# A change to a kernel

A Trainium2 kernel in Tile. Each change is traced through the code before it is run; then its result is given, and at the end why.

## The inputs

From the reference program:

~~~python
D_MODEL = 1024
BATCH = 1
SEQ = 256
DEPTH = 2
GRID_W = 64
CTX_LEN = 256
HEAD_DIM = 64
MIX_HEADS = D_MODEL // HEAD_DIM
A_Q_HEADS = MIX_HEADS // 2
A_KV_HEADS = A_Q_HEADS // 4
B_Q_HEADS = MIX_HEADS - A_Q_HEADS
B_KV_HEADS = B_Q_HEADS // 4
WINDOW = 128
BLOCK = 128
NA_ROWS = 8
NA_COLS = 16
NA_QCOLS = 16
NA_KCOLS = NA_QCOLS + NA_COLS
C_HEADS = D_MODEL // (2 * HEAD_DIM)
C_V_DIM = 2 * HEAD_DIM
D_FF = 4 * D_MODEL
ROPE_THETA = 10000.0
EPS = 1e-6
A_QW = A_Q_HEADS * HEAD_DIM
A_KVW = A_KV_HEADS * HEAD_DIM
B_QW = B_Q_HEADS * HEAD_DIM
B_KVW = B_KV_HEADS * HEAD_DIM
EVEN_WIDTHS = (A_QW, A_KVW, A_KVW, B_QW, B_KVW, B_KVW)
EVEN_IN = A_QW + 2 * A_KVW + B_QW + 2 * B_KVW
EVEN_OUT = A_QW + B_QW
C_QKW = C_HEADS * 2 * HEAD_DIM
C_VW = C_HEADS * C_V_DIM
ODD_IN = 2 * C_QKW + C_VW
MLA_HEADS = D_MODEL // 2 // HEAD_DIM
MLA_NOPE = 64
MLA_ROPE = 32
MLA_QK = MLA_NOPE + MLA_ROPE
MLA_V = HEAD_DIM
Q_LORA = 3 * D_MODEL // 8
KV_LORA = D_MODEL // 4
Q_BLOCK = 128
def setup_inputs(seed=0):
    out = dict(first_inputs(seed))
    for name, value in second_inputs(seed + 1).items():
        if name != "x":
            out[name + "_2"] = value
    return out
def setup_inputs(seed=0):
    import zlib
    import numpy as np
    out = dict(_drawn_inputs(seed))
    spreads = {}
    factors = {'norm1_g': 3.989,
     'a_sink': 8.0,
     'b_rpb': 8.0,
     'lam_q1': 8.0,
     'subln_g': 3.911,
     'attn_norm_2': 4.921,
     'g_cq_2': 8.0,
     'g_ckv_2': 8.0,
     'g_mla_q_2': 8.0,
     'g_mla_k_2': 8.0,
     'g_dil_q_2': 8.0,
     'g_dil_k_2': 8.0,
     'ffn_norm_2': 2.846,
     'conv_b_2': 5.841}
    for name, (base, spread) in spreads.items():
        noise = np.random.default_rng([zlib.crc32(name.encode()), seed]).standard_normal(out[name].shape)
        drawn = base * np.exp(spread * noise) if base else spread * noise
        out[name] = jnp.asarray(drawn.astype(out[name].dtype))
    for name, factor in factors.items():
        out[name] = (out[name] * factor).astype(out[name].dtype)
    return out
~~~

## The kernel

This version passes the check below. Parts that the changes do not touch are left out, as marked.

~~~python
import math
import numpy as np
import concourse.bass as bass
import concourse.tile as tile
from concourse import mybir
F32 = mybir.dt.float32
F32R = mybir.dt.float32r
BF16 = mybir.dt.bfloat16
I32 = mybir.dt.int32
AF = mybir.ActivationFunctionType
OP = mybir.AluOpType
AX = mybir.AxisListType
PSUM = bass.MemoryType.PSUM
DRAM = bass.MemoryType.DRAM
P = 128
D = 1024
NT = 256
KD = D // P
# ... lines 19 to 21 left out
EPS = 1e-6
# ... lines 23 to 25 left out
MLA_SCALE = 96 ** -0.5
# ... lines 27 to 31 left out
def shape_constants():
    p = np.arange(P)[:, None]
    parts = {}
# ... lines 35 to 50 left out
    where, at = {}, 0
# ... lines 52 to 58 left out
             + ((rel % 16 == 0) & (np.abs(rel) <= 1024)))
    logc = np.where(count > 0, -np.log(np.maximum(count, 1)), BIG)
# ... lines 61 to 66 stand in the diff
        self.n = 0
        self.flip = 0
    def name(self, s):
        self.n += 1
        return f"{s}_{self.n}"
    def unit(self, tag, shape=(P, 512), dtype=F32):
        t = self.pu.tile([P, 512], dtype, tag=tag, name=self.name(tag), bufs=self.bufs[tag])
        if len(shape) == 3:
            return t[:, :shape[1] * shape[2]].rearrange("p (a b) -> p a b", a=shape[1])
        return t[:, :shape[1]]
    def ps(self, tag):
        return self.pp.tile([P, 512], F32, tag=tag, name=self.name(tag), bufs=self.banks[tag])
    def small(self, w, dtype=F32):
        return self.psm.tile([P, 8], dtype, tag="sm", name=self.name("sm"))[:, :w]
    def load(self, src, shape):
        _, k, c = shape
        t = self.pw.tile([P, 2048], F32, tag="raw", name=self.name("raw"))
# ... lines 84 to 86 left out
    def weights(self, src, k, c):
        nc = self.nc
        raw, rt = self.load(src, (P, k, c))
        res = []
# ... lines 91 to 99 left out
    def weights_cols(self, src):
        raw, _ = self.load(src, (P, KD, 256))
        res = []
        for f in range(2):
            hi, lo = (v.rearrange("p (k c) -> p k c", k=KD) for v in self.hilo())
            self.split(raw[:, :, f * P:(f + 1) * P], hi, lo)
            res.append((hi, lo))
        return res
    def hilo(self):
        return (self.ph.tile([P, 1024], F32R, tag="hi", name=self.name("hi")),
                self.pl.tile([P, 1024], F32R, tag="lo", name=self.name("lo")))
    def mm3(self, out, lhs, rhs, first, last):
        (lh, ll), (rh, rl) = lhs, rhs
        mm = self.nc.tensor.matmul
        mm(out, lh, rh, start=first, stop=False)
        mm(out, lh, rl, start=False, stop=False)
        mm(out, ll, rh, start=False, stop=last)
    def setup(self):
# ... lines 118 to 124 left out
        self.ident = self.c["ident"]
        va = self.unit("e")
        self.va_rows = {}
        at = 0
# ... lines 129 to 145 left out
        self.cx = [self.pc.tile([P, D], F32, name=f"cx{t}") for t in range(2)]
# ... lines 147 to 149 left out
        ps = self.ps("t")
        nc.tensor.transpose(ps[:, :at], va[:at, :P], self.ident[:at, :at])
        self.va = self.pc.tile([P, P], F32, name="va")
        nc.vector.tensor_copy(self.va[:, :at], ps[:, :at])
        self.mhalf = self.pc.tile([P, 8], F32, name="mhalf")
# ... lines 155 to 157 left out
        cc = self.va[:, 0:16]
        e = self.unit("e")[:, :16]
        nc.scalar.activation(e, cc, AF.Exp, scale=-1.0)
# ... lines 161 to 171 left out
        self.ada = {}
        self.gate = {}
    def col(self, name, k):
        a = self.va_rows[name] + k
        return self.va[:, a:a + 1]
    def rsqrt(self, out, ss, n):
        w = out.shape[1]
        t = self.small(w)
        self.nc.vector.tensor_scalar(t, ss, 1.0 / n, EPS, op0=OP.mult, op1=OP.add)
        self.nc.gpsimd.tensor_tensor(out, t, self.mhalf[:, :w], op=OP.pow)
    def ada_chunk(self, layer, j, bank="y"):
        nc, i = self.nc, self.i
# ... lines 184 to 190 stand in the diff
        for k in range(8):
            g = k % 4
# ... lines 193 to 197 left out
        kind, half = divmod(j, 2)
        if kind in (2, 5):
            for s in range(2):
# ... lines 201 to 206 left out
                self.gate[layer, kind, s, half] = g
            return
        pt = self.ps(bank)
        for q in range(4):
            nc.tensor.transpose(pt[:, q * P:(q + 1) * P], ev[:, q * P:(q + 1) * P], self.ident)
        if half == 0:
            self.ada[layer, kind] = self.pc.tile([P, 8, 2], F32, name=self.name("ada"))
# ... lines 214 to 269 stand in the diff
        if gate is None:
            nc.vector.tensor_tensor(dst[:, cols], ps, dst[:, cols], op=OP.add)
            return
# ... lines 273 to 279 stand in the diff
            for s, dst in streams:
                for t in range(2):
                    ts = slice(t * P, t * P + P)
                    ps = self.ps("y")
                    for k in range(KD):
# ... lines 285 to 312 stand in the diff
                return (ps, (aT[f][0][:, ts], aT[f][1][:, ts]), (wd[f][0][:, c], wd[f][1][:, c]))
            if g < ng - 1:
                for f in range(4):
                    for t in range(2):
                        for h in range(2):
                            self.mm3(*down(y[t][h], f, t, h), g == 0 and f == 0, False)
            else:
                for t in range(2):
                    for h in range(2):
# ... lines 322 to 327 stand in the diff
                        ps = self.ps("t")
                        for f in range(4):
                            self.mm3(*down(ps, f, 2 + t, h), f == 0, f == 3)
# ... lines 331 to 337 stand in the diff
        cos = self.c["rcos"].rearrange("p (t c) -> p t c", t=2)[:, t, None, :].to_broadcast([P, nh, 64])
        sin = self.c["rsin"].rearrange("p (t g r c) -> p t g r c", t=2, g=2, r=2)[:, t]
        s4 = ps.rearrange("p (h g r c) -> p h g r c", g=2, r=2, c=16)
        u = self.unit("e")[:, :nh * 64]
        u4 = u.rearrange("p (h g r c) -> p h g r c", g=2, r=2, c=16)
        nc.vector.tensor_tensor(dst.rearrange("p (h c) -> p h c", c=64), ps.rearrange("p (h c) -> p h c", c=64), cos,
                                op=OP.mult)
        for g in range(2):
            for r in range(2):
                nc.vector.tensor_tensor(u4[:, :, g, r, :], s4[:, :, g, 1 - r, :],
                                        sin[:, g, r, None, :].to_broadcast([P, nh, 16]), op=OP.mult)
        nc.gpsimd.tensor_tensor(dst, dst, u, op=OP.add)
    def split_T(self, srcs, scale=None, rows=P, tag="qk"):
        nc = self.nc
        ps = self.ps("t")
        n = len(srcs) * P
        if n > 256:
            hi, lo = self.unit(tag, dtype=F32R), self.unit(tag, dtype=F32R)
        else:
            u = self.unit(tag, (P, 2, 256), F32R)
            hi, lo = u[:, 0], u[:, 1]
        for t, s in enumerate(srcs):
            nc.tensor.transpose(ps[:rows, t * P:(t + 1) * P], s, self.ident)
        self.split(ps[:rows, :n], hi[:rows, :n], lo[:rows, :n], scale)
        return hi[:rows, :n], lo[:rows, :n]
    def split(self, src, hi, lo, scale=None):
        nc = self.nc
        if scale is None:
            nc.scalar.activation(hi, src, AF.Copy)
            nc.vector.tensor_tensor(lo, src, hi.bitcast(F32), op=OP.subtract)
        else:
            nc.scalar.activation(hi, src, AF.Copy, scale=scale)
            nc.vector.scalar_tensor_tensor(lo, src, scale, hi.bitcast(F32), op0=OP.mult, op1=OP.subtract)
# ... lines 371 to 373 left out
        mm(ps, qh[qs], kh[ks], start=True, stop=False)
        mm(ps, qh[qs], kl[ks], start=False, stop=False)
        mm(ps, ql[qs], kh[ks], start=False, stop=True)
    def biased(self, dst, ps, bias, off, m, nk, init=BIG):
# ... lines 378 to 382 left out
        self.nc.vector.tensor_tensor_reduce(dst, ps, b, 1.0, init, op0=OP.add, op1=OP.min, accum_out=m)
    def exp(self, dst, src, m, d):
        self.nc.scalar.activation(dst, src, AF.Exp, bias=m, scale=-1.0, accum_out=d)
    def with_sink(self, m, d, sink):
        t = self.small(m.shape[1])
        self.nc.scalar.activation(t, m, AF.Exp, bias=sink)
# ... lines 389 to 391 left out
        ps = self.ps("t")
        for k, b in enumerate(blocks):
            nc.tensor.transpose(ps[:, k * P:(k + 1) * P], b, self.ident)
        pt = self.unit("pt")
# ... lines 396 to 398 left out
    def square_unit(self, q, k, rows, ks, bias=None, sink=None, scale=None):
        nc = self.nc
        ps = self.ps("s")
        p3 = ps.rearrange("p (t k) -> p t k", t=2)
# ... lines 403 to 420 left out
    def long_unit(self, q, k, rows, qt, bias, sink=None):
        nc = self.nc
        ps = self.ps("s")
# ... lines 424 to 434 left out
        for kt in range(nk):
# ... lines 436 to 439 left out
    def even_bias(self, h):
        nc = self.nc
        full = self.pbias.tile([P, 640], F32, tag="bias", name=self.name("bias"))
        nc.gpsimd.memset(full[:, 384:], 0.0)
        raw = full[:, :384].rearrange("p (m c) -> p m c", m=6)
# ... lines 445 to 449 left out
        mask = self.c["nmask"][:, None, :].to_broadcast([P, 6, 64])
        nc.vector.scalar_tensor_tensor(raw, raw, -1.0, mask, op0=OP.mult, op1=OP.add)
# ... lines 452 to 462 stand in the diff
        sink = self.pc.tile([P, 2, 8], F32, name="sink")
        s = i["a_sink"]
        nc.scalar.dma_start(sink[:, 0, :], bass.AP(tensor=s.tensor, offset=s.offset, ap=[[0, P], [1, 8]]))
# ... lines 466 to 472 stand in the diff
                elif t < 2 and c == 1:
                    self.rope1(u[:, :P], ps[:, :P], t, 2)
                    nc.scalar.activation(u[:, P:], ps[:, P:], AF.Copy)
                else:
                    nc.scalar.activation(u, ps, AF.Copy)
# ... lines 478 to 481 left out
        kT, qT, bias = {}, {}, {}
        def prep(n):
            part, hp = divmod(n, 4)
            q0, k0 = (0, 512) if part == 0 else (768, 1280)
            if hp % 2 == 0:
                g = hp // 2
                ks = []
                for t in range(4):
                    u = self.yp.tile([P, 128], F32, tag="kd", name=self.name("kd"), bufs=4).rearrange("p (a b) -> p a b", a=2)
                    nc.gpsimd.tensor_copy(u, cols(t, k0 + g * 64, k0 + g * 64 + 64)[:, None, :].to_broadcast([P, 2, 64]))
                    ks.append(u.rearrange("p a b -> p (a b)"))
                kT[part, g] = self.split_T(ks, tag="kT")
            qT[n] = self.split_T([cols(t, q0 + hp * P, q0 + hp * P + P) for t in range(4)], -MIX_SCALE)
            if part == 1:
                bias[n] = [self.even_bias(hp * 2 + half) for half in range(2)]
        oT = [[], []]
        def heads(n):
# ... lines 499 to 512 left out
            hi, lo = self.unit("xT", (P, 2, 256), F32R), self.unit("xT", (P, 2, 256), F32R)
# ... lines 514 to 519 left out
        fill = {1: ((0, 6),), 2: ((0, 7), (0, 8)), 3: ((0, 9), (0, 4)), 4: ((0, 5), (1, 2)), 5: ((1, 3), (1, 0)), 6: ((1, 1),)}
        for n in range(8):
            if n == 3:
                chunk(2)
            if n < 7:
                prep(n + 1)
# ... lines 526 to 544 stand in the diff
        e = self.small(2)
        nc.vector.tensor_reduce(e, pr, axis=AX.X, op=OP.add)
        nc.scalar.activation(e, e, AF.Exp)
        self.nlam = self.pc.tile([P, 1], F32, name="nlam")
        nc.vector.tensor_tensor(self.nlam, e[:, 1:2], e[:, 0:1], op=OP.subtract)
        nc.vector.tensor_scalar(self.nlam, self.nlam, -LAM_INIT, None, op0=OP.add)
# ... lines 551 to 571 stand in the diff
            u = qk[g]
            qT[h] = self.split_T([u[t][:, 0, c] for t in range(2)], -MIX_SCALE)
            kT[h] = self.split_T([u[0][:, 1, c], u[1][:, 1, c], u[2][:, 0, c], u[2][:, 1, c]], tag="kT")
        po = {}
        def head(h):
            g, c = h // 2, slice(h % 2 * P, h % 2 * P + P)
            if h % 2 == 0:
                po[g] = self.ps("o")
            p3 = po[g].rearrange("p (t c) -> p t c", t=2)
# ... lines 581 to 600 left out
        def finish(g):
            sq, ss, r = self.unit("e"), self.small(4), self.small(4)
            p3 = po[g].rearrange("p (n c) -> p n c", n=4)
# ... lines 604 to 614 left out
            hi, lo = self.unit("xT", (P, 2, 256), F32R), self.unit("xT", (P, 2, 256), F32R)
# ... lines 616 to 619 left out
        for h in range(8):
            if h % 2 == 0 and h < 6:
                group(h // 2 + 1)
            if h < 7:
                prep(h + 1)
            head(h)
            if 1 < h < 5:
                self.ada_chunk(1, 2 * h)
# ... lines 628 to 670 stand in the diff
        magic = 1.5 * 2.0 ** 23
        nc.vector.tensor_scalar(n, ang, float(np.float32(1 / (2 * math.pi))), magic, op0=OP.mult, op1=OP.add)
        nc.vector.tensor_scalar(n, n, -magic, None, op0=OP.add)
# ... lines 674 to 685 left out
        nc.vector.tensor_scalar(ab, ab, -1.0, math.pi / 2, op0=OP.mult, op1=OP.add)
# ... lines 687 to 689 left out
        self.msin = self.pc.tile([P, 2, 2, 16], F32, name="msin")
        a3, b3 = ang.rearrange("p (t c) -> p t c", t=2), ab.rearrange("p (t c) -> p t c", t=2)
# ... lines 692 to 705 stand in the diff
        s = scr[:]
        rows = self.pdram.tile([P, 4096], F32, name="rows")
# ... lines 708 to 712 left out
        raw = self.pbias.tile([P, 640], F32, tag="bias", name=self.name("bias"))[:, :384]
        s = self.rows[:]
        nc.scalar.dma_start(raw, bass.AP(tensor=s.tensor, offset=s.offset + h * 512 + P, ap=[[4095, P], [1, 384]]))
        return raw
    def head_norm(self, dst, src, nh, w, eng=None):
        nc = self.nc
        sq, ss, r = self.unit("e"), self.small(nh), self.small(nh)
        s3 = sq[:, :nh * w].rearrange("p (h c) -> p h c", h=nh)
        nc.scalar.activation(s3, src, AF.Square)
        nc.vector.tensor_reduce(ss, s3, axis=AX.X, op=OP.add)
        self.rsqrt(r, ss, w)
        nc.vector.tensor_tensor(dst, src, r[:, :, None].to_broadcast([P, nh, w]), op=OP.mult)
# ... lines 725 to 731 left out
        nc.vector.tensor_tensor(dst, src, cos, op=OP.mult)
        nc.vector.tensor_tensor(dst, dst, u.rearrange("p h r c -> p h (r c)"), op=OP.add)
    def dense_heads(self, items, vs, bias=(None, None)):
        po = self.ps("o")
        pts = [self.square_unit(q, k, rows, slice(0, 256), b) for (q, k, rows), b in zip(items, bias)]
        self.values(po[:, :256], pts, vs, 256)
        hl = self.unit("xT", (P, 2, 256), F32R)
        self.split(po[:, :256], hl[:, 0], hl[:, 1])
# ... lines 740 to 763 stand in the diff
                ss, r = self.lss[t], self.small(2)
                u = self.unit("e")
                nc.scalar.activation(u[:, :384], cq[:, :384], AF.Square, accum_out=ss[:, 0:1])
                nc.scalar.activation(u[:, :256], ckv[:, :256], AF.Square, accum_out=ss[:, 1:2])
                nc.scalar.activation(u[:, :32], ckv[:, 256:288], AF.Square, accum_out=ss[:, 2:3])
                self.rsqrt(r[:, 0:1], ss[:, 0:1], 384)
# ... lines 770 to 777 left out
        def latents_T():
            for k in range(5):
                g = self.col("g_cq_2", l * 3 + k) if k < 3 else self.col("g_ckv_2", l * 2 + k - 3)
                a = k * P if k < 3 else (k - 3) * P
                cT.append(self.split_T([u[k // 3][:, a:a + P] for u in lat], g, tag="gate"))
        def latent_heads(grp):
# ... lines 784 to 786 left out
            qn, kn, kv = [], [], []
            for t in range(2):
                ts = slice(t * P, t * P + P)
                pq = self.ps("y")
                for k in range(3):
                    self.mm3(pq[:, :384], (cT[k][0][:, ts], cT[k][1][:, ts]), wq[k], k == 0, k == 2)
# ... lines 793 to 827 stand in the diff
                h0 = n % 2 * 2
                qT[n] = [self.split_T([u[:, h0 + half, :] for u in qn], rows=96) for half in range(2)]
                kT[n] = [self.split_T([u[:, h0 + half, :] for u in kn], rows=96, tag="kT") for half in range(2)]
        def heads(n):
# ... lines 832 to 864 stand in the diff
        for g in range(ng):
            c0 = g * 256
            us = [self.weights_cols(wu[:, o + c0:o + c0 + 256]) for o in (0, FF2)]
            aT = []
            for f in range(2):
                ps = self.ps("st"[f])
                p3 = ps.rearrange("p (a b) -> p a b", a=2)
                t = self.unit("e", (P, 2, 256))
                for a in range(2):
                    wh, wl = us[a][f]
                    for k in range(KD):
                        self.mm3(p3[:, a], (wh[:, k], wl[:, k]), (his[k], los[k]), k == 0, k == KD - 1)
                    cc = l * 44 + a * NFF2 + g * 2 + f
                    vb = self.vb
# ... lines 879 to 889 left out
            ws = self.weights(wd[c0:c0 + 256, :], 2, D)
# ... lines 891 to 893 left out
            if g < ng - 1:
                for f in range(2):
                    for t in range(2):
                        for h in range(2):
                            self.mm3(*down(f, t, h), g == 0 and f == 0, False)
            else:
                for t in range(2):
                    for h in range(2):
# ... lines 902 to 907 stand in the diff
        self.bufs = {"xT": 16, "A": 12, "qk": 4, "kT": 4, "e": 4, "pt": 2, "gate": 6}
        with (tc.tile_pool(name="pc", bufs=1) as self.pc, tc.tile_pool(name="pr", bufs=1) as self.pr,
              tc.tile_pool(name="pw", bufs=3) as self.pw, tc.tile_pool(name="ph", bufs=6) as self.ph,
              tc.tile_pool(name="pl", bufs=6) as self.pl, tc.tile_pool(name="psm", bufs=32) as self.psm,
              tc.tile_pool(name="yp", bufs=2) as self.yp, tc.tile_pool(name="pp", bufs=8, space=PSUM) as self.pp,
              tc.tile_pool(name="pdram", bufs=1, space=DRAM) as self.pdram,
              tc.tile_pool(name="pbias", bufs=3) as self.pbias, tc.tile_pool(name="pu", bufs=1) as self.pu):
            self.whole = stages > 1
            self.setup()
            self.even_layer()
            if stages > 1:
# ... lines 919 to 926 stand in the diff
        'g_mla_k_2', 'g_dil_q_2', 'g_dil_k_2', 'w_out_2', 'ffn_norm_2', 'w_up_2', 'conv_w_2', 'conv_b_2', 'w_down_2']
def build(nc, inputs, stages=5):
    arrays, aps = {}, {}
    given = {n: np.ascontiguousarray(inputs[n]) for n in _INS}
    given["const_a"], given["const_b"] = CONST_A, CONST_B
# ... lines 932 to 945 left out
~~~

## The check

Each version is built for the chip and then run in the instruction-level simulator with its race detector on. The run must end, and the outputs must be finite and agree with the reference within bounds. A version can fail by a data race, a semaphore race, a deadlock, NaN or inf, wrong values, a read of memory that it has not written, or a refusal by the build. The simulator fills memory that was never written with NaN and refuses most reads of bytes that still belong to an earlier tile. Tile gives a tile its slot at its first write; tiles of one tag take their slots in the order in which the code first writes them, while other ready work may be reordered; a deadlock over slots is found when the kernel is built.

## Change 1, to the kernel above

~~~diff
--- before.py
+++ after.py
@@ -61,6 +61,55 @@
     b = np.concatenate([hot, np.broadcast_to(logc[None, :], (32, 512))], axis=1)
     return np.ascontiguousarray(a, np.float32), where, np.ascontiguousarray(b, np.float32)
 CONST_A, WHERE_A, CONST_B = shape_constants()
+ALL = ((0, 0), (0, 1), (1, 0), (1, 1))
+LATENT = ALL[:2]
+class Features:
+    def __init__(self, net, scale, bias=None, joint=False, tag=lambda n: "xT"):
+        self.net, self.scale, self.bias, self.joint, self.tag = net, scale, bias, joint, tag
+        self.slots, self.r = {}, {}
+    def parts(self, s):
+        s = 0 if self.joint else s
+        if s not in self.slots:
+            nt = 512 if self.joint else 256
+            per = 512 // nt
+            his, los = [], []
+            for n in range(KD // per):
+                hi, lo = (self.net.unit(self.tag(2 * n + q), dtype=F32R) for q in range(2))
+                his += [hi[:, q * nt:(q + 1) * nt] for q in range(per)]
+                los += [lo[:, q * nt:(q + 1) * nt] for q in range(per)]
+            self.slots[s] = his, los
+        return self.slots[s]
+    def columns(self, s, t):
+        a = (s * 256 if self.joint else 0) + t * P
+        return slice(a, a + P)
+    def tile(self, s, t, k):
+        his, los = self.parts(s)
+        c = self.columns(s, t)
+        return his[k][:, c], los[k][:, c]
+    def fill(self, s, t, src, r=None, halves=(0, 1)):
+        net, nc = self.net, self.net.nc
+        if r is not None:
+            self.r[s, t] = r
+        if (s, t) not in self.r:
+            self.r[s, t] = net.rms(src)
+        r = self.r[s, t]
+        for h in halves:
+            u = net.unit("qk")
+            nc.vector.tensor_scalar(u, src[h], r, D ** 0.5, op0=OP.mult, op1=OP.mult)
+            ps = net.ps("t")
+            for q in range(4):
+                nc.tensor.transpose(ps[:, q * P:(q + 1) * P], u[:, q * P:(q + 1) * P], net.ident)
+            for q in range(4):
+                k, v = h * 4 + q, ps[:, q * P:(q + 1) * P]
+                hi, lo = self.tile(s, t, k)
+                if self.bias is None:
+                    net.split(v, hi, lo, self.scale(k, s))
+                else:
+                    y = net.yp.tile([P, 256], F32, tag="y", name=net.name("y"))[:, :P]
+                    nc.scalar.activation(y, v, AF.Identity, scale=self.scale(k, s), bias=self.bias(k, s))
+                    net.split(y, hi, lo)
+def halves(x):
+    return x[:, :512], x[:, 512:]
 class Net:
     def __init__(self, tc, ins, out):
         self.tc, self.nc, self.i, self.out = tc, tc.nc, ins, out
@@ -184,7 +233,7 @@
         ps = self.ps(bank)
         t = self.ph.tile([P, 1024], F32, tag="hi", name=self.name("ev"))
         ev, b = t[:, :512], t[:1, 512:]
-        nc.sync.dma_start(b, i["ada_b"][layer:layer + 1, j * 512:(j + 1) * 512])
+        nc.scalar.dma_start(b, i["ada_b"][layer:layer + 1, j * 512:(j + 1) * 512])
         raws = [self.load(i["ada_w"][layer, h * 512:(h + 1) * 512, j * 512:(j + 1) * 512], (P, 4, 512))[0]
                 for h in range(2)]
         bg = j % 4
@@ -214,56 +263,32 @@
         t = self.ada[layer, kind]
         nc.vector.tensor_reduce(t[:, half * 4:half * 4 + 4, :],
                                 pt.rearrange("p (q g m) -> p q m g", q=4, g=4)[:, :, 0:2, :], axis=AX.X, op=OP.add)
-        if kind in (1, 4) and half == 1:
-            a = self.va_rows["norm1_g" if kind == 1 else "norm2_g"] + layer * 8
-            g = self.va[:, a:a + 8]
+        if kind in (1, 4):
+            a = self.va_rows["norm1_g" if kind == 1 else "norm2_g"] + layer * 8 + half * 4
+            g, t = self.va[:, a:a + 4], t[:, half * 4:half * 4 + 4, :]
             nc.vector.tensor_scalar(t, t, 1.0, None, op0=OP.add)
-            nc.vector.tensor_tensor(t, t, g[:, :, None].to_broadcast([P, 8, 2]), op=OP.mult)
-    def rms(self, src, scratch):
-        ss, r = self.small(1), self.small(1)
-        self.nc.scalar.activation(scratch.bitcast(BF16), src, AF.Square, accum_out=ss)
-        self.rsqrt(r, ss, D)
+            nc.vector.tensor_tensor(t, t, g[:, :, None].to_broadcast([P, 4, 2]), op=OP.mult)
+    def ada_column(self, layer, kind):
+        return lambda k, s: self.ada[layer, kind][:, k, s:s + 1]
+    def sum_squares(self, halves):
+        ss, u = self.small(2), self.unit("pt")
+        for h, v in enumerate(halves):
+            self.nc.scalar.activation(u[:, h * 256:h * 256 + 256].bitcast(BF16), v, AF.Square, accum_out=ss[:, h:h + 1])
+        return ss
+    def rms(self, halves):
+        ss, r = self.sum_squares(halves), self.small(1)
+        self.nc.vector.tensor_scalar(r, ss[:, 0:1], D * EPS, ss[:, 1:2], op0=OP.add, op1=OP.add)
+        self.nc.gpsimd.tensor_tensor(r, r, self.mhalf[:, :1], op=OP.pow)
         return r
-    def to_features(self, srcs, scale, bias=None):
-        nc = self.nc
-        nt = len(srcs) * P
-        per = 512 // nt
-        tiles = [self.unit("qk") for _ in srcs]
-        rs = [self.rms(t, u) for t, u in zip(srcs, tiles)]
-        his, los = [], []
-        for k in range(KD):
-            if k % 4 == 0:
-                if k:
-                    tiles = [self.unit("qk") for _ in srcs]
-                for t, r, u in zip(srcs, rs, tiles):
-                    nc.vector.tensor_scalar(u, t[:, k * P:k * P + 512], r, None, op0=OP.mult)
-            if k % per == 0:
-                ps, hi, lo = self.ps("t"), self.unit("xT", dtype=F32R), self.unit("xT", dtype=F32R)
-            o = (k % per) * nt
-            for t, u in enumerate(tiles):
-                nc.tensor.transpose(ps[:, o + t * P:o + (t + 1) * P], u[:, (k % 4) * P:(k % 4 + 1) * P], self.ident)
-            for s in range(len(srcs) // 2):
-                sl = slice(o + s * 256, o + s * 256 + 256)
-                if bias is None:
-                    self.split(ps[:, sl], hi[:, sl], lo[:, sl], scale(k, s))
-                else:
-                    y = self.yp.tile([P, 256], F32, tag="y", name=self.name("y"))
-                    nc.vector.tensor_scalar(y, ps[:, sl], scale(k, s), bias(k, s), op0=OP.mult, op1=OP.add)
-                    self.split(y, hi[:, sl], lo[:, sl])
-            his.append(hi[:, o:o + nt])
-            los.append(lo[:, o:o + nt])
-        return his, los
     def project(self, xT, toks, w, c0, c1):
-        his, los = xT
         n = c1 - c0
         step = 2048 // n // 2 * 2
         ws = [v for k in range(0, KD, step)
               for v in self.weights(w[k * P:min(k + step, KD) * P, c0:c1], min(step, KD - k), n)]
-        for t in toks:
-            s = slice(t * P, (t + 1) * P)
+        for s, t in toks:
             ps = self.ps("y")
             for k in range(KD):
-                self.mm3(ps[:, :n], (his[k][:, s], los[k][:, s]), ws[k], k == 0, k == KD - 1)
+                self.mm3(ps[:, :n], xT.tile(s, t, k), ws[k], k == 0, k == KD - 1)
             yield ps
     def add_gated(self, dst, cols, ps, gate):
         nc = self.nc
@@ -273,7 +298,7 @@
         t = self.unit("e")
         nc.vector.tensor_tensor(t, ps, gate, op=OP.mult)
         nc.vector.tensor_tensor(dst[:, cols], dst[:, cols], t, op=OP.add)
-    def out_proj(self, oT, streams, w, gates):
+    def out_proj(self, oT, streams, w, gates, done):
         for h in range(2):
             c = slice(h * 512, h * 512 + 512)
             ws = [v for q in range(2) for v in self.weights(w[q * 512:(q + 1) * 512, c], 4, 512)]
@@ -285,28 +310,32 @@
                         oh, ol = oT[s][k]
                         self.mm3(ps, (oh[:, ts], ol[:, ts]), ws[k], k == 0, k == KD - 1)
                     self.add_gated(dst[t], c, ps, gates(s, h))
-    def mlp(self, layer, xT, nt, gates, filler=lambda g: None):
-        nc = self.nc
-        his, los = xT
+                    if h == 1:
+                        done(s, t)
+    def mlp(self, layer, xT, nt, gates, done, tag="A", filler=lambda g: None):
+        nc = self.nc
+        his, los = xT.parts(0)
         w1, w2 = self.i["mlp_w1"][layer], self.i["mlp_w2"][layer]
         y = [[self.ps("yo"[h]) for h in range(2)] for _ in range(2)]
         ng = FF // 512
         for g in range(ng):
             c0 = g * 512
             aT = []
-            for f in range(4):
-                if f % 2 == 0:
-                    wu = self.weights_cols(w1[:, c0 + f * P:c0 + f * P + 256])
-                ps = self.ps("s" if nt == 512 else "st"[f % 2])
-                wh, wl = wu[f % 2]
-                for k in range(KD):
-                    self.mm3(ps[:, :nt], (wh[:, k], wl[:, k]), (his[k], los[k]), k == 0, k == KD - 1)
-                r, ah, al = self.unit("e"), self.unit("A", dtype=F32R), self.unit("A", dtype=F32R)
-                nc.scalar.activation(r[:, :nt], ps[:, :nt], AF.Relu)
-                nc.scalar.activation(ah[:, :nt], r[:, :nt], AF.Square)
-                nc.vector.scalar_tensor_tensor(r[:, :nt], ps[:, :nt], 0.0, r[:, :nt], op0=OP.max, op1=OP.mult)
-                nc.vector.tensor_tensor(al[:, :nt], r[:, :nt], ah[:, :nt].bitcast(F32), op=OP.subtract)
-                aT.append((ah, al))
+            for f in range(0, 4, 2):
+                wu = self.weights_cols(w1[:, c0 + f * P:c0 + f * P + 256])
+                pss = [self.ps("s" if nt == 512 else "st"[j]) for j in range(2)]
+                parts = (slice(0, 256), slice(256, 512)) if g == 0 and f == 0 and nt == 512 else (slice(0, nt),)
+                for c in parts:
+                    for (wh, wl), ps in zip(wu, pss):
+                        for k in range(KD):
+                            self.mm3(ps[:, c], (wh[:, k], wl[:, k]), (his[k][:, c], los[k][:, c]), k == 0, k == KD - 1)
+                for ps in pss:
+                    r, ah, al = self.unit("e"), self.unit(tag, dtype=F32R), self.unit(tag, dtype=F32R)
+                    nc.scalar.activation(r[:, :nt], ps[:, :nt], AF.Relu)
+                    nc.scalar.activation(ah[:, :nt], r[:, :nt], AF.Square)
+                    nc.vector.scalar_tensor_tensor(r[:, :nt], ps[:, :nt], 0.0, r[:, :nt], op0=OP.max, op1=OP.mult)
+                    nc.vector.tensor_tensor(al[:, :nt], r[:, :nt], ah[:, :nt].bitcast(F32), op=OP.subtract)
+                    aT.append((ah, al))
             wd = [w for q in range(2) for w in self.weights(w2[c0 + q * 256:c0 + (q + 1) * 256, :], 2, D)]
             def down(ps, f, t, h):
                 ts, c = slice(t * P, t * P + P), slice(h * 512, h * 512 + 512)
@@ -322,6 +351,7 @@
                         for f in range(4):
                             self.mm3(*down(y[t][h], f, t, h), False, f == 3)
                         self.add_gated(self.x[t], slice(h * 512, h * 512 + 512), y[t][h], gates(0, h))
+                    done(0, t)
             if nt == 512:
                 for t in range(2):
                     for h in range(2):
@@ -331,7 +361,9 @@
                         u = self.unit("e")
                         c = slice(h * 512, h * 512 + 512)
                         nc.vector.tensor_tensor(u, ps, gates(1, h), op=OP.mult)
-                        nc.gpsimd.tensor_tensor(self.cx[t][:, c], self.cx[t][:, c], u, op=OP.add)
+                        (nc.vector if g == ng - 1 else nc.gpsimd).tensor_tensor(self.cx[t][:, c], self.cx[t][:, c], u, op=OP.add)
+                    if g == ng - 1:
+                        done(1, t)
             filler(g)
     def rope1(self, dst, ps, t, nh):
         nc = self.nc
@@ -452,11 +484,15 @@
         return full
     def even_layer(self):
         nc, i = self.nc, self.i
-        for j in (2, 3, 0, 1):
-            self.ada_chunk(0, j)
         w = i["even_w_in"][0]
-        sc, sh = self.ada[0, 1], self.ada[0, 0]
-        xT = self.to_features(self.x + self.cx, lambda k, s: sc[:, k, s:s + 1], lambda k, s: sh[:, k, s:s + 1])
+        sc, sh = self.ada_column(0, 1), self.ada_column(0, 0)
+        xT = Features(self, sc, sh, joint=True)
+        for h in range(2):
+            self.ada_chunk(0, 2 + h)
+            self.ada_chunk(0, h)
+            for s, src in enumerate((self.x, self.cx)):
+                for t in range(2):
+                    xT.fill(s, t, halves(src[t]), halves=(h,))
         self.rpb = self.pdram.tile([64, 3720], F32, name="rpb")
         r = i["b_rpb"]
         nc.scalar.dma_start(self.rpb, bass.AP(tensor=r.tensor, offset=r.offset, ap=[[0, 64], [1, 3720]]))
@@ -466,7 +502,7 @@
         nc.vector.tensor_scalar(sink[:, 1, :], sink[:, 0, :], -1.0, None, op0=OP.mult)
         qkv = [[None] * 3 for _ in range(4)]
         def chunk(c):
-            for t, ps in enumerate(self.project(xT, range(4), w, c * 512, c * 512 + 512)):
+            for t, ps in enumerate(self.project(xT, ALL, w, c * 512, c * 512 + 512)):
                 u = self.unit("A")
                 if t < 2 and c == 0:
                     self.rope1(u, ps, t, 8)
@@ -526,19 +562,26 @@
             heads(n)
             for l, j in fill.get(n, ()):
                 self.ada_chunk(l, j)
-        self.out_proj(oT, ((0, self.x), (1, self.cx)), i["even_w_out"][0], lambda s, h: self.gate[0, 2, s, h])
+        xT = Features(self, self.ada_column(0, 4), self.ada_column(0, 3), joint=True, tag=lambda n: "A" if n < 12 else "kT")
+        res = (self.x, self.cx)
+        self.out_proj(oT, ((0, self.x), (1, self.cx)), i["even_w_out"][0], lambda s, h: self.gate[0, 2, s, h],
+                      lambda s, t: xT.fill(s, t, halves(res[s][t])))
         for j in (10, 11):
             self.ada_chunk(0, j)
-        sc2, sh2 = self.ada[0, 4], self.ada[0, 3]
-        xT = self.to_features(self.x + self.cx, lambda k, s: sc2[:, k, s:s + 1], lambda k, s: sh2[:, k, s:s + 1])
+        self.odd_xT = Features(self, self.ada_column(1, 1), self.ada_column(1, 0))
+        setup = self.second_setup()
         self.mlp(0, xT, 512, lambda s, h: self.gate[0, 5, s, h],
-                 lambda g: (self.second_setup(), self.lam()) if g == 1 and self.whole else None)
-    def lam(self):
+                 (lambda s, t: self.odd_xT.fill(s, t, halves(res[s][t]))) if self.whole else lambda s, t: None, "xT",
+                 lambda g: next(setup, None) if self.whole else None)
+    def lam_load(self):
         nc, i = self.nc, self.i
         t = self.unit("kT")
         for n, name in enumerate(("lam_q1", "lam_k1", "lam_q2", "lam_k2")):
             s = i[name]
             nc.scalar.dma_start(t[:, n * 64:n * 64 + 64], bass.AP(tensor=s.tensor, offset=s.offset, ap=[[0, P], [1, 64]]))
+        return t
+    def lam(self, t):
+        nc = self.nc
         v = t[:, :256].rearrange("p (m two c) -> p m two c", m=2, two=2)
         pr = t[:, 256:384].rearrange("p (m c) -> p m c", m=2)
         nc.vector.tensor_tensor(pr, v[:, :, 0, :], v[:, :, 1, :], op=OP.mult)
@@ -551,21 +594,20 @@
     def odd_layer(self):
         nc, i = self.nc, self.i
         w = i["odd_w_in"][0]
-        sc, sh = self.ada[1, 1], self.ada[1, 0]
-        xT = self.to_features(self.x + self.cx, lambda k, s: sc[:, k, s:s + 1], lambda k, s: sh[:, k, s:s + 1])
+        xT = self.odd_xT
         qk, vs, qT, kT, oT = {}, {}, {}, {}, []
         def group(g):
             c = g * 256
             qk[g] = [self.unit("A", (P, 2, 256)) for _ in range(3)]
             vs[g] = [self.unit("A", (P, 2, 256)) for _ in range(2)]
-            for t, ps in enumerate(self.project(xT, range(4), w, 1024 + c, 1024 + c + 256)):
+            for t, ps in enumerate(self.project(xT, LATENT, w, c, c + 256)):
+                self.rope1(qk[g][t][:, 0], ps[:, :256], t, 4)
+            for t, ps in enumerate(self.project(xT, ALL, w, 1024 + c, 1024 + c + 256)):
                 if t < 2:
                     self.rope1(qk[g][t][:, 1], ps[:, :256], t, 4)
                 else:
                     nc.scalar.activation(qk[g][2][:, t - 2], ps[:, :256], AF.Copy)
-            for t, ps in enumerate(self.project(xT, range(2), w, c, c + 256)):
-                self.rope1(qk[g][t][:, 0], ps[:, :256], t, 4)
-            for t, ps in enumerate(self.project(xT, range(4), w, 2048 + c, 2048 + c + 256)):
+            for t, ps in enumerate(self.project(xT, ALL, w, 2048 + c, 2048 + c + 256)):
                 nc.scalar.activation(vs[g][t // 2][:, t % 2], ps[:, :256], AF.Copy)
         def prep(h):
             g, c = h // 2, slice(h % 2 * P, h % 2 * P + P)
@@ -628,43 +670,65 @@
                 self.ada_chunk(1, 2 * h + 1)
         for j in (10, 11):
             self.ada_chunk(1, j)
-        self.out_proj([oT], ((0, self.x),), i["odd_w_out"][0], lambda s, h: self.gate[1, 2, s, h])
-        sc2, sh2 = self.ada[1, 4], self.ada[1, 3]
-        xT = self.to_features(self.x, lambda k, s: sc2[:, k, s:s + 1], lambda k, s: sh2[:, k, s:s + 1])
-        self.mlp(1, xT, 256, lambda s, h: self.gate[1, 5, s, h])
-        fg = [self.unit("A") for _ in range(3)]
+        xT = Features(self, self.ada_column(1, 4), self.ada_column(1, 3))
+        self.out_proj([oT], ((0, self.x),), i["odd_w_out"][0], lambda s, h: self.gate[1, 2, s, h],
+                      lambda s, t: xT.fill(0, t, halves(self.x[t])))
+        fg = [self.unit("kT") for _ in range(2)]
         f = i["final_g"]
         for h in range(2):
             nc.scalar.dma_start(fg[h], bass.AP(tensor=f.tensor, offset=f.offset + h * 512, ap=[[0, P], [1, 512]]))
-        for t in range(2):
-            r = self.rms(self.x[t], fg[2])
+        self.second_xT = self.second_features("attn_norm_2", 0)
+        def done(s, t):
+            src = halves(self.x[t])
+            ss = self.sum_squares(src)
+            v = [self.unit("gate") for _ in range(2)]
             for h in range(2):
-                c = slice(h * 512, h * 512 + 512)
-                nc.vector.scalar_tensor_tensor(self.x[t][:, c], self.x[t][:, c], r, fg[h], op0=OP.mult, op1=OP.mult)
+                nc.vector.tensor_tensor(v[h], src[h], fg[h], op=OP.mult)
+            sv = self.sum_squares(v)
+            r = self.small(2)
+            nc.vector.tensor_scalar(r[:, 0:1], ss[:, 0:1], D * EPS, ss[:, 1:2], op0=OP.add, op1=OP.add)
+            nc.vector.tensor_scalar(r[:, 1:2], r[:, 0:1], EPS, sv[:, 0:1], op0=OP.mult, op1=OP.add)
+            nc.vector.tensor_tensor(r[:, 1:2], r[:, 1:2], sv[:, 1:2], op=OP.add)
+            nc.gpsimd.tensor_tensor(r, r, self.mhalf[:, :2], op=OP.pow)
+            self.second_xT.fill(0, t, v, r=r[:, 1:2])
+            for h in range(2):
+                nc.gpsimd.tensor_scalar(src[h], v[h], r[:, 0:1], D ** 0.5, op0=OP.mult, op1=OP.mult)
+        self.mlp(1, xT, 256, lambda s, h: self.gate[1, 5, s, h], done)
+    def second_features(self, norm, l):
+        return Features(self, lambda k, s: self.col(norm, l * 8 + k))
     def second_setup(self):
         nc, i = self.nc, self.i
         self.vb = self.pc.tile([P, 4, 88], F32, name="vb")
-        ps = self.ps("t")
-        for n in range(4):
-            u = self.unit("kT")
+        us = [self.unit("qk") for _ in range(4)]
+        for n, u in enumerate(us):
             if n < 3:
                 for l in range(2):
                     nc.scalar.dma_start(u[l * 44:(l + 1) * 44, :P], i["conv_w_2"][l, n].rearrange("(k p) -> k p", p=P))
             else:
                 nc.scalar.dma_start(u[:88, :P], i["conv_b_2"].rearrange("l (k p) -> (l k) p", p=P))
-            nc.tensor.transpose(ps[:, n * P:n * P + 88], u[:88, :P], self.ident[:88, :88])
-        nc.vector.tensor_copy(self.vb, ps.rearrange("p (n c) -> p n c", n=4)[:, :, :88])
         self.gm = self.pc.tile([P, 2, 2, 96], F32, name="gm")
         for n, name in enumerate(("g_mla_q_2", "g_mla_k_2")):
             g = i[name]
             nc.scalar.dma_start(self.gm[:, n], bass.AP(tensor=g.tensor, offset=g.offset, ap=[[0, P], [96, 2], [1, 96]]))
-        nc.vector.tensor_scalar(self.gm[:, 0], self.gm[:, 0], -MLA_SCALE, None, op0=OP.mult)
         pos_i = self.pc.tile([P, 2], I32, name="pos_i")
         pos = i["positions_2"]
         nc.scalar.dma_start(pos_i, bass.AP(tensor=pos.tensor, offset=pos.offset, ap=[[1, P], [P, 2]]))
+        lam = self.lam_load()
+        yield
+        ps = self.ps("t")
+        for n, u in enumerate(us):
+            nc.tensor.transpose(ps[:, n * P:n * P + 88], u[:88, :P], self.ident[:88, :88])
+        nc.vector.tensor_copy(self.vb, ps.rearrange("p (n c) -> p n c", n=4)[:, :, :88])
+        self.lam(lam)
+        nc.vector.tensor_scalar(self.gm[:, 0], self.gm[:, 0], -MLA_SCALE, None, op0=OP.mult)
+        cb = [self.unit("qk")[:32] for _ in range(2)]
+        for n in range(2):
+            nc.scalar.dma_start(cb[n], i["const_b"][:, n * 512:n * 512 + 512])
+        rb = self.small(8)
+        nc.scalar.dma_start(rb[:32], i["rel_bias_2"])
         pf = self.small(2)
         nc.vector.tensor_copy(pf, pos_i)
-        u = self.unit("kT")
+        u = self.unit("qk")
         ang, n, ab = u[:, 0:32], u[:, 32:64], u[:, 64:96]
         for t in range(2):
             nc.vector.tensor_scalar(ang[:, t * 16:t * 16 + 16], self.c["inv"], pf[:, t:t + 1], None, op0=OP.mult)
@@ -692,14 +756,10 @@
         for r in range(2):
             nc.scalar.activation(self.mcos[:, :, r, :], b3, AF.Sin)
             nc.scalar.activation(self.msin[:, :, r, :], a3, AF.Sin, scale=(-1.0, 1.0)[r])
-        cb = [self.unit("kT")[:32] for _ in range(2)]
-        for n in range(2):
-            nc.scalar.dma_start(cb[n], i["const_b"][:, n * 512:n * 512 + 512])
-        rb = self.small(8)
-        nc.scalar.dma_start(rb[:32], i["rel_bias_2"])
+        yield
         ps = self.ps("t")
         nc.tensor.matmul(ps[:8, :], rb[:32], cb[0], start=True, stop=True)
-        t8 = self.unit("kT")
+        t8 = self.unit("qk")
         nc.vector.scalar_tensor_tensor(t8[:8], ps[:8, :], -1.0, cb[1][:8], op0=OP.mult, op1=OP.add)
         scr = self.pdram.tile([8, 512], F32, name="scr")
         nc.scalar.dma_start(scr, t8[:8])
@@ -740,24 +800,27 @@
         return hl[:, 0], hl[:, 1]
     def second_layer(self, l):
         nc, i = self.nc, self.i
-        xT = self.to_features(self.x, lambda k, s: self.col("attn_norm_2", l * 8 + k))
+        xT = self.second_xT
         w = i["w_in_2"][l]
         qT, kT, oT, mla = {}, {}, {}, {}
-        dil = [[self.unit("A", (P, 2, 256)) for _ in range(2)] for _ in range(3)]
+        dil = {}
         def dilated(g):
+            qk = [self.unit("A", (P, 2, 256)) for _ in range(2)]
+            v = self.unit("A", (P, 2, 256))
+            dil[g] = qk, v
             for c in range(3):
                 c0 = 672 + c * 512 + g * 256
-                for t, ps in enumerate(self.project(xT, range(2), w, c0, c0 + 256)):
+                for t, ps in enumerate(self.project(xT, LATENT, w, c0, c0 + 256)):
                     if c < 2:
-                        self.head_norm(dil[c][t][:, g].rearrange("p (h c) -> p h c", h=4),
+                        self.head_norm(qk[t][:, c].rearrange("p (h c) -> p h c", h=4),
                                        ps[:, :256].rearrange("p (h c) -> p h c", h=4), 4, 64)
                     else:
-                        nc.scalar.activation(dil[c][t][:, g], ps[:, :256], AF.Copy)
+                        nc.scalar.activation(v[:, t], ps[:, :256], AF.Copy)
         lat = []
         def latents():
             raw = [[self.unit("xT") for _ in range(2)] for _ in range(2)]
             for h, (a, b) in enumerate(((0, 384), (384, 672))):
-                for t, ps in enumerate(self.project(xT, range(2), w, a, b)):
+                for t, ps in enumerate(self.project(xT, LATENT, w, a, b)):
                     nc.scalar.activation(raw[t][h][:, :b - a], ps[:, :b - a], AF.Copy)
             for t in range(2):
                 cq, ckv = raw[t]
@@ -793,35 +856,37 @@
                 pk = self.ps("y")
                 for k in range(2):
                     self.mm3(pk, (cT[3 + k][0][:, ts], cT[3 + k][1][:, ts]), wk[k], k == 0, k == 1)
-                q = self.unit("A")[:, :384].rearrange("p (h c) -> p h c", h=4)
+                u, v = self.unit("A"), self.unit("A")
+                q, kk = (z[:, :384].rearrange("p (h c) -> p h c", h=4) for z in (u, v))
                 self.head_norm(q, pq[:, :384].rearrange("p (h c) -> p h c", h=4), 4, 96)
                 nc.gpsimd.tensor_tensor(q, q, gq[:, None, :].to_broadcast([P, 4, 96]), op=OP.mult)
                 self.rope2(q[:, :, 64:], q[:, :, 64:], t, 4)
                 qn.append(q)
-                v = self.unit("A")
-                nc.scalar.activation(v, pk, AF.Copy)
-                v3 = v.rearrange("p (h c) -> p h c", h=4)
+                p3 = pk.rearrange("p (h c) -> p h c", h=4)
                 sq, ss, r = self.unit("e"), self.small(4), self.small(4)
                 s3 = sq[:, :256].rearrange("p (h c) -> p h c", h=4)
-                nc.scalar.activation(s3, v3[:, :, :64], AF.Square)
+                nc.scalar.activation(s3, p3[:, :, :64], AF.Square)
                 nc.vector.tensor_reduce(ss, s3, axis=AX.X, op=OP.add)
                 nc.vector.tensor_scalar(ss, ss, self.lss[t][:, 2:3], None, op0=OP.add)
                 self.rsqrt(r, ss, 96)
-                kk = self.unit("A")[:, :384].rearrange("p (h c) -> p h c", h=4)
-                nc.vector.tensor_tensor(kk[:, :, :64], v3[:, :, :64], r[:, :, None].to_broadcast([P, 4, 64]), op=OP.mult)
+                vs = []
+                for z, h in ((u, 0), (v, 2)):
+                    nc.scalar.activation(z[:, 384:].rearrange("p (h c) -> p h c", h=2), p3[:, h:h + 2, 64:], AF.Copy)
+                    vs += [z[:, 384:448], z[:, 448:]]
+                kv.append(vs)
+                nc.vector.tensor_tensor(kk[:, :, :64], p3[:, :, :64], r[:, :, None].to_broadcast([P, 4, 64]), op=OP.mult)
                 nc.gpsimd.tensor_tensor(kk[:, :, :64], kk[:, :, :64], gk[:, None, :64].to_broadcast([P, 4, 64]), op=OP.mult)
                 nc.vector.tensor_tensor(kk[:, :, 64:], self.lkr[t][:, 0, None, :].to_broadcast([P, 4, 32]),
                                         r[:, :, None].to_broadcast([P, 4, 32]), op=OP.mult)
                 kn.append(kk)
-                kv.append(v3)
             mla[grp] = (qn, kn, kv)
         bias = {}
         def prep(n):
             if n < 4:
                 c = slice(n % 2 * P, n % 2 * P + P)
                 g = n // 2
-                qT[n] = self.split_T([u[:, g, c] for u in dil[0]], self.col("g_dil_q_2", l))
-                kT[n] = self.split_T([u[:, g, c] for u in dil[1]], self.col("g_dil_k_2", l), tag="kT")
+                qT[n] = self.split_T([u[:, 0, c] for u in dil[g][0]], self.col("g_dil_q_2", l))
+                kT[n] = self.split_T([u[:, 1, c] for u in dil[g][0]], self.col("g_dil_k_2", l), tag="kT")
                 bias[n] = [self.dilated_bias(n * 2 + half) for half in range(2)]
             else:
                 qn, kn, _ = mla[n // 2 - 2]
@@ -832,33 +897,37 @@
             if n < 4:
                 c = [slice((n % 2 * 2 + half) * 64, (n % 2 * 2 + half) * 64 + 64) for half in range(2)]
                 oT[4 + n] = self.dense_heads([(qT[n], kT[n], slice(half * 64, half * 64 + 64)) for half in range(2)],
-                                             [[dil[2][kt][:, n // 2, cc] for cc in c] for kt in range(2)], bias[n])
+                                             [[dil[n // 2][1][:, kt, cc] for cc in c] for kt in range(2)], bias[n])
             else:
                 kv, h0 = mla[n // 2 - 2][2], n % 2 * 2
                 oT[n - 4] = self.dense_heads([(qT[n][half], kT[n][half], slice(0, 96)) for half in range(2)],
-                                             [[kv[kt][:, h0 + half, 64:] for half in range(2)] for kt in range(2)])
+                                             [[kv[kt][h0 + half] for half in range(2)] for kt in range(2)])
+        latents()
         dilated(0)
+        latents_T()
+        latent_heads(0)
+        order = (0, 1, 4, 5, 2, 3, 6, 7)
         prep(0)
-        for n in range(8):
-            if n == 0:
+        for m, n in enumerate(order):
+            if m == 0:
                 dilated(1)
-            elif n == 1:
-                latents()
-            elif n == 2:
-                latents_T()
-            elif n == 3:
-                latent_heads(0)
-            elif n == 4:
+            elif m == 2:
                 latent_heads(1)
-            if n < 7:
-                prep(n + 1)
+            if m < 7:
+                prep(order[m + 1])
             heads(n)
-        self.out_proj([oT], ((0, self.x),), i["w_out_2"][l], lambda s, h: None)
-        xT = self.to_features(self.x, lambda k, s: self.col("ffn_norm_2", l * 8 + k))
-        self.ffn(l, xT)
-    def ffn(self, l, xT):
+        xT = self.second_features("ffn_norm_2", l)
+        self.out_proj([oT], ((0, self.x),), i["w_out_2"][l], lambda s, h: None, lambda s, t: xT.fill(0, t, halves(self.x[t])))
+        self.second_xT = self.second_features("attn_norm_2", 1)
+        def done(s, t):
+            if l == 0:
+                self.second_xT.fill(0, t, halves(self.x[t]))
+            else:
+                nc.sync.dma_start(self.out[0, t * P:(t + 1) * P, :], self.x[t])
+        self.ffn(l, xT, done)
+    def ffn(self, l, xT, done):
         nc, i = self.nc, self.i
-        his, los = xT
+        his, los = xT.parts(0)
         wu, wd = i["w_up_2"][l], i["w_down_2"][l]
         y = [[self.ps("yo"[h]) for h in range(2)] for _ in range(2)]
         ng = NFF2 // 2
@@ -902,6 +971,7 @@
                         for f in range(2):
                             self.mm3(*down(f, t, h), False, f == 1)
                         self.add_gated(self.x[t], slice(h * 512, h * 512 + 512), y[t][h], None)
+                    done(0, t)
     def emit(self, stages=5):
         tc = self.tc
         self.banks = {"y": 2, "o": 2, "s": 2, "t": 2}
@@ -919,8 +989,9 @@
                 self.odd_layer()
             for l in range(min(2, stages - 2)):
                 self.second_layer(l)
-            for t in range(2):
-                self.nc.sync.dma_start(self.out[0, t * P:(t + 1) * P, :], self.x[t])
+            if stages < 4:
+                for t in range(2):
+                    self.nc.sync.dma_start(self.out[0, t * P:(t + 1) * P, :], self.x[t])
 _INS = ['x', 'c', 'ctx', 'c_ctx', 'ada_w', 'ada_b', 'norm1_g', 'norm2_g', 'even_w_in', 'even_w_out', 'a_sink', 'b_rpb',
         'odd_w_in', 'odd_w_out', 'lam_q1', 'lam_k1', 'lam_q2', 'lam_k2', 'subln_g', 'mlp_w1', 'mlp_w2', 'final_g',
         'positions_2', 'rel_bias_2', 'attn_norm_2', 'w_in_2', 'g_cq_2', 'g_ckv_2', 'w_uq_2', 'w_ukv_2', 'g_mla_q_2',
~~~

### Trace

1. Hunks in order.
   - `Features`: up to 16 units of a chosen tag, "qk" staging, "t" banks, "y" scratch, `r` in tag "sm".
   - `ada_chunk`: the bias DMA moves to the scalar queue, and the (1+scale)·g step works per half.
   - `rms`/`sum_squares`: "pt" scratch and "sm".
   - `project`/`out_proj`: (s, t) token pairs and a `done` callback.
   - `mlp`: paired up banks, a `tag` argument for aT, `done`, and DVE for the last cx add.
   - `even_layer`: halves interleaved. The mlp features sit on "A"/"kT", aT on "xT", and `second_setup` is a generator fed through `filler`.
   - `lam` split into `lam_load` ("kT") and `lam`.
   - `odd_layer`: group order, `fg` on "kT", and a fused final norm in `done` using "gate".
   - `second_setup`: "kT" becomes "qk", with two `yield`s.
   - `second_layer`: new dil layout, values kept in spare columns of "A" tiles, new order of heads.
   - `ffn`/`emit`: `done`, and the output DMA moved.

2. Is the new rms the same number? `rms` forms ss0 + D·EPS + ss1, raises it to the power held in `mhalf`, and `fill` multiplies by `D ** 0.5`. With power -0.5 this is (ss/D + EPS)^-0.5. The square output `u[:, h*256:h*256+256].bitcast(BF16)` is 256 fp32 columns seen as 512 bf16, which matches the 512-wide half. It agrees.

3. Does the first even fill read modulation that is not yet written? At h=0, `ada_chunk(0, 2)` gives kind 1 half 0 and `ada_chunk(0, 0)` gives kind 0 half 0. These write k = 0..3, and `fill(..., halves=(0,))` uses k = h*4+q = 0..3. At h=1, chunks 3 and 1 write k = 4..7. `+1` and `g` are applied to `t[:, half*4:half*4+4, :]` with `va` columns shifted by half*4. Every read follows its write.

4. Are four "r" tiles safe between the halves? Four `rms` calls take 8 "sm" tiles out of 32, and the live `r` tiles are released only after their last read. Slots suffice.

5. Which slots do the mlp(0) features take? `joint=True` gives nt=512, per=1, so n = 0..7, with tags for indices 0..15. `"A" if n < 12 else "kT"` puts 0..11 on the 12 "A" slots and 12..15 on "kT". `self.bufs` gives "kT" 4 slots, so k = 6 and 7 (hi and lo) fill "kT" completely. They are first written in `done` of `out_proj`, before `mlp` starts. Earlier "A" and "kT" tiles have their last uses in prep and heads, so these can be filled.

6. How long are those four held? In `mlp`, every trip g = 0..7 runs `self.mm3(ps[:, c], ..., (his[k][:, c], los[k][:, c]), ...)` for k up to 7. Here ng = FF // 512 and D_FF is 4096, so ng = 8. The "kT" slots are therefore released only after the up matmuls of g = 7, f = 2.

7. What runs at `filler(0)`? `next(setup, None)` runs the generator to its first `yield`: four "qk" units with their DMAs, `gm`, `pos_i`, then `lam = self.lam_load()`. That function does `t = self.unit("kT")` and issues four DMAs into it. This is a fifth "kT" tile while four are live, so its first write needs step 6's release. Is that only a delay? Tile may run other ready work, so the scalar queue alone proves nothing. The dependants must be followed.

8. `filler(1)`: transposes of `us` and the copy to `vb` do not need lam. `self.lam(lam)` computes `pr` inside the "kT" tile, then `e = self.small(2)` gets its first write from `tensor_reduce(e, pr, ...)`. So an "sm" tile waits on the lam tile. Next in code order on the same tag come `rb = self.small(8)`, written by the DMA from `rel_bias_2`, and `pf = self.small(2)`. Tiles of one tag are first written in code order, so `rb` is written after `e`, although "sm" has 32 slots.

9. `filler(2)`: `ps = self.ps("t")`, first written by `nc.tensor.matmul(ps[:8, :], rb[:32], cb[0], ...)`. It reads `rb`, so this "t" tile's first write is behind `e`, hence behind the lam DMA, hence behind the up matmuls of g = 7.

10. Does g = 7 need a later "t" tile? With nt == 512 every trip runs the context part: `ps = self.ps("t")`, then `self.mm3(*down(ps, f, 2 + t, h), f == 0, f == 3)`. At g = 3 this is the next "t" tile in code order after step 9's, so its first write waits for step 9's.

11. Can the up matmuls of g = 4..7 go ahead without it? aT takes `self.unit(tag, ...)` with tag "xT": 4 f × 2 = 8 tiles per trip, and 16 slots hold two trips. The g = 3 tiles are read by the blocked context matmuls, so their 8 slots stay taken. g = 4 takes the other 8, freed by g = 2. The first `ah` of g = 5 then has no slot. Its "s" banks (2) are not drained until `ah` and `al` are written, so the up matmuls for later f and for g = 6 and 7 cannot start. The cycle closes: lam "kT" slot → g = 7 up matmuls → aT slots of g = 3 → context "t" tile of g = 3 → relative-bias matmul → `rb` → `e` → lam "kT" tile.

12. Does a line open the cycle? `self.whole = stages > 1` is true with `stages=5`, so the filler runs. The only other use between is the "t" tile of the `us` transposes, which does not read lam. The printed lines show "kT": 4 and no different count. Nothing breaks it.

13. Other places, briefly.
    - In the odd layer, `done` multiplies on gpsimd, `nc.gpsimd.tensor_scalar(src[h], v[h], ...)`, with all operands in SBUF. The Trainium skill's page on PSUM bars GpSimd only from PSUM.
    - The folded norm for `second_xT` is (sv + EPS·(ss + D·EPS))^-0.5 · D^0.5, which equals the norm of the normalised row.
    - In `latent_heads` values go to z[:, 384:512], beside the 384 columns of `q` or `kk`, without overlap.
    - The order 0, 1, 4, 5, 2, 3, 6, 7 has `latent_heads(0)` and `dilated(1)` before their preps.

14. Weighing: steps 7 to 11 give a cycle over slots that holds on every schedule obeying the first-write order. A deadlock of this kind is found at build time, before any value exists. Steps 2 to 5 and 13 give no earlier failure. The forecast is that the build reports a deadlock, with the "kT" tile of `lam_load` in it.

Verdict before the run: it deadlocks (chance of passing: 8 in 100).

### Result

The version deadlocked.

~~~text
DeadlockException: Deadlock detected!
Tile kT_804_3434 (needed by I-3435, InstDMACopy from kernel.py::581) is waiting for a slot of tag 'kT' of pool 'pu' (bufs=4); all of that tag's slots are held by kT_671_2749, kT_672_2750, kT_673_2751, kT_674_2752.
Tile s_964_4416 (needed by I-4418, InstMatmult from kernel.py::163) is waiting for a slot of tag 's' of pool 'pp' (bufs=2); all of that tag's slots are held by s_951_4342, s_952_4343.
Tile hi_973_4482 (needed by I-4484, InstActivation from kernel.py::398) is waiting for a slot of tag 'hi' of pool 'ph' (bufs=6); all of that tag's slots are held by hi_929_4202, hi_931_4206, hi_934_4212, hi_936_4216, hi_960_4408, hi_962_4412.
Tile raw_1003_4686 (needed by I-4687, InstDMACopy from kernel.py::134) is waiting for a slot of tag 'raw' of pool 'pw' (bufs=3); all of that tag's slots are held by raw_972_4480, raw_977_4490, raw_990_4612.
If the tiles on a line above must be live at the same time, raise bufs= for their tag or give some of them another tag.
  line 1014, in kernel: arrays = build(nc, inputs)
  line 1007, in build: with tile.TileContext(nc) as tc:
~~~

## Trying a fix

Steps 5 to 11 found it: kT_671 to kT_674 are the features of k = 6 and 7, kT_804 is the tile of `lam_load`. It needs a free tag: "pt". Behind it, `done(1, 0)` asks for "xT" slots that g = 7's aT holds until t = 1's context matmuls, queued behind its "t" banks.

~~~diff
--- before.py
+++ after.py
@@ -363,5 +363,6 @@
                         nc.vector.tensor_tensor(u, ps, gates(1, h), op=OP.mult)
                         (nc.vector if g == ng - 1 else nc.gpsimd).tensor_tensor(self.cx[t][:, c], self.cx[t][:, c], u, op=OP.add)
-                    if g == ng - 1:
+                if g == ng - 1:
+                    for t in range(2):
                         done(1, t)
             filler(g)
@@ -576,5 +577,5 @@
     def lam_load(self):
         nc, i = self.nc, self.i
-        t = self.unit("kT")
+        t = self.unit("pt")
         for n, name in enumerate(("lam_q1", "lam_k1", "lam_q2", "lam_k2")):
             s = i[name]
~~~

The two "pt" slots serve only square scratch around `mlp`, so the lam DMA no longer waits for g = 7. Latent features take the 8 "xT" slots of g = 6; context features take those of g = 7 after both context tiles are computed. No count or space total grows. The remaining risk is another slot cycle or wrong value in the odd or second layers, some of whose lines are left out. Chance of passing: 80 in 100.

The patched version passed the check.

The pass confirms that moving lam off "kT" opens the cycle; it does not test the reordered `done(1, t)` alone, nor a chip. The patch cures the fault for the check. It gives up only the place of the t = 0 context `done` ahead of t = 1's context matmuls.

"Steps 5 to 11 found it" is too wide: step 11's aT link is false, since the "e" tiles stop g = 4. The forecast weighed left-out lines.

## Why change 1 failed

The deciding rule, given with the check, is that tiles of one tag are first written in code order; a tile that waits holds back every later one of its tag.

The last link is the "e" tag. The tiles `u = self.unit("e")` of g = 3's context part wait for their "t" tiles, and `r` of g = 4 is the next "e" tile. Its "s" banks are not drained.

Before the change features sat on "xT" and aT on "A", so "kT" was free for lam.

On a chip. The build stops while the instructions are being ordered, so no program exists and nothing reaches a chip.

The trace in hindsight. The forecast was right. Steps 5 to 10 decided it. The message confirms the "kT" pair and settles step 7's "Is that only a delay?".

Step 11 is false in "g = 4 takes the other 8, freed by g = 2", in "The first `ah` of g = 5 then has no slot", and so in the "aT slots of g = 3" link of its cycle. Step 14's "Steps 7 to 11 give a cycle over slots" rests on that link too; the cycle is real, but it closes through the "e" tiles. Progress ends at g = 4, f = 0; no "xT" tile is listed as waiting.

Step 12's "The only other use between is the "t" tile of the `us` transposes" is a miscount: the context parts of g = 1 and g = 2 take four "t" tiles each as well.

To carry over. When operands held through a whole loop move to another tag, list every tile of that tag first written inside the loop. Then follow what waits on it through the first-write order of each tag it touches, small scratch tags included.
